# A change to a kernel

A Trainium2 kernel in Tile. Each change is traced through the code before it is run; then its result is given, and at the end why.

## The inputs

From the reference program:

~~~python
D_MODEL = 1024
BATCH = 1
SEQ = 2048
DEPTH = 1
DEC_BATCH = 1
DEC_SEQ = 1024
PAST_LEN = 128
CONV_WIDTH = 512
CONV_KERNEL = 31
N_HEADS = 4
HEAD_DIM = 64
V_DIM = 2 * HEAD_DIM
ATTN_WIDTH = N_HEADS * V_DIM
QK_WIDTH = N_HEADS * 2 * HEAD_DIM
ROPE_THETA = 10000.0
Q_BLOCK = 128
ALPHA = (2.0 * DEPTH) ** 0.25
BETA = (8.0 * DEPTH) ** -0.25
LN_EPS = 1e-5
SPLIT_SIZES = (CONV_WIDTH, CONV_WIDTH, CONV_WIDTH,
               QK_WIDTH, QK_WIDTH, ATTN_WIDTH,
               ATTN_WIDTH,
               D_MODEL, D_MODEL)
IN_WIDTH = sum(SPLIT_SIZES)
SPLIT_POINTS = tuple(int(v) for v in np.cumsum(SPLIT_SIZES)[:-1])
kernel_name = "hybrid_conformer_diffattn_encoder"
_first_inputs = setup_inputs
_narrow_inputs = setup_inputs
~~~

The reference program's inputs, by name, type and shape:

~~~text
x_prompt: float32 [1, 2048, 1024]
x_sample: float32 [1, 1024, 1024]
w_in: float32 [1, 1024, 5632]
b_in: float32 [1, 5632]
conv_dw: float32 [1, 31, 512]
conv_dw_b: float32 [1, 512]
conv_ln_g: float32 [1, 512]
conv_ln_b: float32 [1, 512]
w_conv_proj: float32 [1, 512, 1024]
b_conv_proj: float32 [1, 1024]
lam_q1: float32 [1, 64]
lam_k1: float32 [1, 64]
lam_q2: float32 [1, 64]
lam_k2: float32 [1, 64]
subln_g: float32 [1, 128]
w_attn_o: float32 [1, 512, 1024]
w_out: float32 [1, 1024, 1024]
b_out: float32 [1, 1024]
ln_g: float32 [1, 1024]
ln_b: float32 [1, 1024]
~~~

## The kernel

This version passes the check below. Parts that the changes do not touch are left out, as marked.

~~~python
import math
from collections import defaultdict
from contextlib import ExitStack
import numpy as np
import concourse.bass as bass
import concourse.tile as tile
from concourse import mybir
from concourse._compat import with_exitstack
F32 = mybir.dt.float32
F32R = mybir.dt.float32r
AF = mybir.ActivationFunctionType
ALU = mybir.AluOpType
PSUM = bass.MemoryType.PSUM
DRAM = bass.MemoryType.DRAM
P = 128
DM = 1024
KT = DM // P
CW = 512
CT = CW // P
TAPS = 31
HALO = (TAPS - 1) // 2
NH = 4
HD = 64
TB = 1024
LENS = (2048, 1024)
LAM_INIT = 0.8 - 0.6 * math.exp(-0.3 * 0)
ALPHA = 2.0 ** 0.25
EPS = 1e-5
SCALE = 1.0 / math.sqrt(HD)
KAPPA = 2.0 ** -11
LAGS = (8, 8)
NE = 8
CONV_N = TB + 16
NST = NH * sum(LENS) // P
ROOT_MAX = 1.8446742e19
GLU_A, GLU_B, CGATE, Q, K, V, AGATE, MCONV, MATTN = 0, 2, 4, 6, 8, 10, 12, 14, 18
@with_exitstack
def encoder_kernel(ctx: ExitStack, tc: tile.TileContext, t: dict):
    nc = tc.nc
    const = ctx.enter_context(tc.tile_pool(name="const", bufs=1))
    dram = ctx.enter_context(tc.tile_pool(name="dram", bufs=1, space=DRAM))
    cloads = []
    def cload(name, shape):
        cloads.append((const.tile(shape, F32, name=name), t[name]))
        return cloads[-1][0]
    bin_sb = cload("b_in_cols", [P, 44])
    dw_sb = cload("conv_dw", [P, CT, TAPS])
    cvec = cload("conv_vecs", [P, 3, CT])
# ... lines 49 to 51 left out
    ones_c = const.tile([P, P], F32R, name="ones_c")
    nc.vector.memset(ones_c.bitcast(F32), 1.0 / CW)
    ones1 = const.tile([P, 2], F32R, name="ones1")
    nc.vector.memset(ones1.bitcast(F32), 1.0)
    eps_t = const.tile([P, 1], F32, name="eps_t")
    nc.vector.memset(eps_t, EPS)
    zeros = const.tile([P, HALO], F32, name="zeros")
    nc.vector.memset(zeros, 0.0)
    qd, kd, vd, sd, sr, ud, cgd, agd, mcd, mad, ogd, ssqd, rrd = ([] for _ in range(13))
    for g, L in enumerate(LENS):
        qd.append([dram.tile([2, P, L], F32, name=f"qd{g}_{h}") for h in range(NH)])
        kd.append([dram.tile([2, P, L], F32, name=f"kd{g}_{h}") for h in range(NH)])
        vd.append(dram.tile([2, L // P, P, CW], F32, name=f"vd{g}"))
        sd.append([dram.tile([P, L], F32, name=f"sd{g}_{i}") for i in range(CT)])
        sr.append([dram.tile([P, L], F32, name=f"sr{g}_{i}") for i in range(CT)])
        ud.append([dram.tile([P, L + 2 * HALO], F32, name=f"ud{g}_{i}") for i in range(CT)])
        cgd.append([dram.tile([P, L], F32, name=f"cgd{g}_{i}") for i in range(CT)])
        agd.append([dram.tile([P, L], F32, name=f"agd{g}_{i}") for i in range(CT)])
        mcd.append([dram.tile([P, L], F32, name=f"mcd{g}_{i}") for i in range(KT)])
        mad.append([dram.tile([P, L], F32, name=f"mad{g}_{i}") for i in range(KT)])
        ssqd.append(dram.tile([NH * L // P, P], F32, name=f"ssqd{g}"))
        rrd.append(dram.tile([NH, L], F32, name=f"rrd{g}"))
        ogd.append([dram.tile([P, L], F32, name=f"ogd{g}_{i}") for i in range(NH)])
    def split(pool, tag, src, shape, bufs, lo_engine=None):
        hi = pool.tile(shape, F32R, name=tag + "h", bufs=bufs)
        lo = pool.tile(shape, F32R, name=tag + "l", bufs=bufs)
        nc.scalar.activation(hi, src, AF.Copy)
        (lo_engine or nc.vector).tensor_sub(lo, src, hi.bitcast(F32))
        return hi, lo
    def mm3(ps, a, b, first, last):
        (ah, al), (bh, bl) = a, b
        nc.tensor.matmul(ps, ah, bh, start=first, stop=False)
        nc.tensor.matmul(ps, al, bh, start=False, stop=False)
        nc.tensor.matmul(ps, ah, bl, start=False, stop=last)
    with ExitStack() as st:
        pool = lambda **k: st.enter_context(tc.tile_pool(reuse_waits="tile", **k))
# ... lines 88 to 91 left out
        cv = pool(name="a_cv", bufs=1)
# ... lines 93 to 95 left out
        tick, at = [0], defaultdict(list)
        def later(n, f):
            at[tick[0] + n].append(f)
        def begin_tick():
            for f in at.pop(tick[0], ()):
                f()
        def end_tick(taps):
            pump(taps)
            tick[0] += 1
        def load_raw(src, parts=1):
            raw = ld.tile([P, TB], F32, name="raw")
            for c in halves(parts):
                nc.sync.dma_start(raw[:, c], src[:, c] if parts > 1 else src)
            return raw
        def halves(parts):
            return [slice(i * TB // parts, (i + 1) * TB // parts) for i in range(parts)]
        def w_tiles():
            return [wp.tile([P, KT, 256], F32R, name=n) for n in ("wh", "wl")]
        def split_w(w, k0, k1, raw):
            hi, lo = (x[:, k0:k1] for x in w)
            raw = raw.rearrange("p (k f) -> p k f", f=256)
            nc.scalar.activation(hi, raw, AF.Copy)
            nc.gpsimd.tensor_sub(lo, raw, hi.bitcast(F32))
        class Weights:
            def __init__(self, c):
                self.raw = [load_raw(t["w_in"][c, :, i:i + 4]) for i in (0, 4)]
                self.w = None
            def split(self, i):
                if self.w is None:
                    self.w = w_tiles()
                split_w(self.w, 4 * i, 4 * i + 4, self.raw[i])
        def conv_unit(g, c, t0, t1):
            n = t1 - t0
            u = cv.tile([P, CONV_N + 2 * HALO], F32, name="uc", bufs=2)[:, :n + 2 * HALO]
            nc.sync.dma_start(u, ud[g][c][:, t0:t1 + 2 * HALO])
            acc = cv.tile([P, CONV_N], F32, name="acc", bufs=2)[:, :n]
            yield
            for k in range(TAPS):
                src = u[:, k:k + n]
                if k == 0:
                    nc.vector.tensor_scalar(acc, src, dw_sb[:, c, 0:1], cvec[:, 0, c:c + 1], op0=ALU.mult, op1=ALU.add)
                else:
                    nc.vector.scalar_tensor_tensor(acc, src, dw_sb[:, c, k:k + 1], acc, op0=ALU.mult, op1=ALU.add)
                yield
            nc.sync.dma_start(sr[g][c][:, t0:t1], acc)
        def norm(g, n):
            r = slice(n * 512, (n + 1) * 512)
            xs = [cv.tile([P, 512], F32, name="lx", bufs=CT) for _ in range(CT)]
            for c in range(CT):
                nc.sync.dma_start(xs[c], sr[g][c][:, r])
            tmp = lambda: cv.tile([P, 512], F32, name="lt", bufs=2)
            def sum4(parts):
                a, b = tmp(), tmp()
                nc.gpsimd.tensor_add(a, parts[0], parts[1])
                nc.gpsimd.tensor_add(b, parts[2], parts[3])
                nc.gpsimd.tensor_add(a, a, b)
                return split(cv, "lm", a, [P, 512], 1, nc.gpsimd)
            def mean(parts):
                m = psB.tile([P, 512], F32, name="psB")
                for i, part in enumerate(parts):
                    nc.tensor.matmul(m, ones_c, part, start=i == 0, stop=i == 1)
                return m
            yield 3
            parts = sum4(xs)
            yield 3
            m = mean(parts)
            yield 1
            sq = []
            for x in xs:
                nc.vector.tensor_sub(x, x, m)
                sq.append(cv.tile([P, 512], F32, name="lq", bufs=CT))
                nc.scalar.activation(sq[-1], x, AF.Square)
            yield 1
            parts = sum4(sq)
            yield 3
            m = mean(parts)
            yield 1
            rs = tmp()
            nc.scalar.activation(rs, m, AF.Sqrt, bias=eps_t)
            nc.vector.reciprocal(rs, rs)
            yield 1
            sg = [cv.tile([P, 512], F32, name="lq", bufs=CT) for _ in xs]
            for c, x in enumerate(xs):
                nc.vector.tensor_mul(x, x, rs)
                nc.scalar.activation(sg[c], x, AF.Sigmoid, bias=cvec[:, 2, c:c + 1], scale=cvec[:, 1, c:c + 1])
            yield 1
            for c, x in enumerate(xs):
                nc.vector.tensor_scalar(x, x, cvec[:, 1, c:c + 1], cvec[:, 2, c:c + 1], op0=ALU.mult, op1=ALU.add)
                nc.gpsimd.tensor_mul(x, x, sg[c])
                nc.sync.dma_start(sd[g][c][:, r], x)
            yield 2
        convs, norms = [], []
        def run_norms(it=None):
            if it is None:
                if not norms:
                    return
                it = norm(*norms.pop(0))
            n = next(it, None)
            if n is None:
                normer[0] = False
                start_norm()
            else:
                later(n, lambda: run_norms(it))
        normer = [False]
        def start_norm():
            if norms and not normer[0]:
                normer[0] = True
                later(1, run_norms)
        def pump(n):
            while n and convs:
                g, c, t0, t1, it = convs[0]
                if next(it, "end") == "end":
                    convs.pop(0)
                    if c == CT - 1:
                        done[g] = t1
                        while (normed[g] + 1) * 512 <= t1:
                            norms.append((g, normed[g]))
                            normed[g] += 1
                        start_norm()
                else:
                    n -= 1
        done, normed = [0, 0], [0, 0]
        order = [GLU_B, GLU_A, GLU_B + 1, GLU_A + 1, K, CGATE, K + 1, CGATE + 1, Q, AGATE, Q + 1, AGATE + 1, V, V + 1]
        order += list(range(MCONV, MCONV + 4)) + list(range(MATTN, MATTN + 4))
        def etile():
            return ev.tile([P, TB], F32, name="ev")
        class Block:
            def __init__(self, bi):
                self.bi, (self.g, self.b) = bi, blocks[bi]
                self.xs, self.glub = [], {}
                g, L, p0 = self.g, LENS[self.g], self.b * TB
                self.cos, self.sin = (cv.tile([P, TB], F32, name=n) for n in ("cos", "sin"))
                nc.sync.dma_start(self.cos, t["cos"][:, p0:p0 + TB])
                nc.sync.dma_start(self.sin, t["sin"][:, p0:p0 + TB])
                if self.b == 0:
                    for c in range(CT):
                        nc.sync.dma_start(ud[g][c][:, 0:HALO], zeros)
                        nc.sync.dma_start(ud[g][c][:, HALO + L:], zeros)
        def evac(B, c, j, ps):
            g, f, t0 = B.g, 2 * c + j, B.b * TB
            bias = bin_sb[:, f:f + 1]
            if c in (GLU_B, GLU_B + 1):
                B.glub[j] = s = etile()
                nc.scalar.activation(s, ps, AF.Sigmoid, bias=bias)
            elif c in (GLU_A, GLU_A + 1):
                s = B.glub[j]
                nc.vector.scalar_tensor_tensor(s, ps, bias, s, op0=ALU.add, op1=ALU.mult)
                nc.sync.dma_start(ud[g][2 * (c - GLU_A) + j][:, HALO + t0:HALO + t0 + TB], s)
            elif c in (CGATE, CGATE + 1, AGATE, AGATE + 1):
                s = etile()
                nc.scalar.activation(s, ps, AF.Sigmoid, bias=bias)
                nc.vector.scalar_tensor_tensor(s, ps, bias, s, op0=ALU.add, op1=ALU.mult)
                dst, i = (cgd, 2 * (c - CGATE) + j) if c < AGATE else (agd, 2 * (c - AGATE) + j)
                nc.sync.dma_start(dst[g][i][:, t0:t0 + TB], s)
            elif c >= MCONV:
                s = evm.tile([P, TB], F32, name="evm")
                nc.scalar.activation(s, ps, AF.Sigmoid, bias=bias)
                dst, i = (mcd, 2 * (c - MCONV) + j) if c < MATTN else (mad, 2 * (c - MATTN) + j)
                nc.sync.dma_start(dst[g][i][:, t0:t0 + TB], s)
            else:
                h = 2 * (c - (Q if c < K else K)) + j
                q, sw, qc = etile(), etile(), etile()
                nc.scalar.activation(q, ps, AF.Identity, bias=bias)
                nc.vector.scalar_tensor_tensor(qc, ps, bias, B.cos, op0=ALU.add, op1=ALU.mult)
                for a in range(4):
                    d = a ^ 1
                    nc.sync.dma_start(sw[d * 32:(d + 1) * 32], q[a * 32:(a + 1) * 32])
                def rotate():
                    nc.gpsimd.tensor_mul(sw, sw, B.sin)
                    nc.gpsimd.tensor_add(qc, qc, sw)
                def finish():
                    nc.scalar.activation(sw.bitcast(F32R), qc, AF.Copy)
                    nc.vector.tensor_sub(qc, qc, sw)
                    dst = qd if c < K else kd
                    nc.sync.dma_start(dst[g][h][0, :, t0:t0 + TB], sw)
                    nc.sync.dma_start(dst[g][h][1, :, t0:t0 + TB], qc)
                later(1, rotate)
                later(3, finish)
        def evac_v(B, c, t4, ps):
            o = (c - V) * 256
            vt, vh = etile(), etile()
            vt4, vh4 = (x.rearrange("p (t e) -> p t e", e=256) for x in (vt, vh))
            for i in range(4):
                nc.vector.tensor_add(vt4[:, i], ps[:, i * 256:(i + 1) * 256], bv[:, o:o + 256])
            def finish():
                nc.scalar.activation(vh.bitcast(F32R), vt, AF.Copy)
                nc.vector.tensor_sub(vt, vt, vh)
                for i, x in enumerate((vh4, vt4)):
                    r = B.b * 8 + t4 * 4
                    nc.sync.dma_start(vd[B.g][i, r:r + 4, :, o:o + 256].rearrange("t p e -> p t e"), x)
            later(1, finish)
        def load_x(raw, parts=1):
            hi = xp.tile([P, TB], F32R, name="xh")
            lo = xp.tile([P, TB], F32R, name="xl")
            for c in halves(parts):
                nc.scalar.activation(hi[:, c], raw[:, c], AF.Copy)
                nc.vector.tensor_sub(lo[:, c], raw[:, c], hi.bitcast(F32)[:, c])
            return hi, lo
        def mm(B, ps, w, j, k):
            for a, x in ((0, 0), (0, 1), (1, 0)):
                for n in range(2):
                    nc.tensor.matmul(ps[:, n * 512:(n + 1) * 512], w[a][:, k, j * P:(j + 1) * P],
                                     B.xs[k][x][:, n * 512:(n + 1) * 512],
                                     start=k == 0 and a == 0 and x == 0, stop=k == KT - 1 and a == 1)
        blocks = [(0, 0), (0, 1), (1, 0)]
        seq = [(bi, c) for bi in range(len(blocks)) for c in order]
        warm = cv.tile([P, 1], F32, name="warm")
        bv = cv.tile([P, CW], F32, name="bv")
        neglam, lscale, kscale, thr, epsl, gsub = (const.tile([P, 1], F32, name=n) for n in
                                                   ("neglam", "lscale", "kscale", "thr", "epsl", "gsub"))
        def lambdas():
            lprod = cv.tile([P, 2, HD], F32, name="lprod")
            nc.vector.tensor_mul(lprod, lamv[:, 0:4:2, :], lamv[:, 1:4:2, :])
            lsum = const.tile([P, 2], F32, name="lsum")
            nc.vector.reduce_sum(lsum, lprod, axis=mybir.AxisListType.X)
            nc.vector.tensor_scalar_min(lsum, lsum, 85.0)
            lexp = const.tile([P, 2], F32, name="lexp")
# ... lines 313 to 325 left out
            nc.vector.tensor_scalar_mul(gsub, subg, 1.0 - LAM_INIT)
        eng = mybir.EngineType
        with tc.manual_schedule(engines={eng.PE, eng.DVE, eng.Activation, eng.Pool}):
            nc.scalar.activation(warm, eps_t, AF.Sigmoid)
            ws, xs = [w_tiles()], []
            with tc.manual_schedule(engines={eng.SP}):
                for k in range(KT):
                    if k % 4 == 0:
                        raw = ld.tile([P, TB], F32, name="raw")
                    part = raw[:, k % 4 * 256:(k % 4 + 1) * 256]
                    nc.sync.dma_start(part, t["w_in"][order[0], :, k])
                    split_w(ws[0], k, k + 1, part)
                    parts = 1 if k else 2
                    xs.append(load_x(load_raw(t["xT"][0, :, k, :], parts), parts))
                nxt_w = Weights(order[1])
                B = Block(0)
# ... lines 342 to 344 left out
            lamv = cv.tile([P, 4, HD], F32, name="lam")
            nc.scalar.dma_start(lamv, bass.AP(tensor=t["lam"].tensor, offset=t["lam"].offset, ap=[[0, P], [HD, 4], [1, HD]]))
            nc.sync.dma_start(bv, bass.AP(tensor=t["b_v"].tensor, offset=t["b_v"].offset, ap=[[0, P], [1, CW]]))
            later(5, lambdas)
            for si, (bi, c) in enumerate(seq):
                w = ws.pop(0)
                last, first = c == order[-1], c == order[0]
                rate = (2, 2, 3)[bi]
                coming = nxt_w
                def prepare_w(i):
                    global_next = si + 2
                    if coming is not None:
                        coming.split(i)
                        if i == 1:
                            ws.append(coming.w)
                            return Weights(seq[global_next][1]) if global_next < len(seq) else None
                    return None
                made = [None]
                def step(i):
                    begin_tick()
                    if i < 2:
                        made[0] = prepare_w(i)
                if c in (V, V + 1):
                    for t4 in range(TB // P // 4):
                        ps = psA.tile([P, TB], F32, name="psA")
# ... lines 370 to 379 left out
                elif last or first:
                    nxt = []
                    raws = [load_raw(t["xT"][bi + 1, :, k, :]) for k in range(2)] if last and bi + 1 < len(blocks) else []
                    def next_x():
                        k = len(nxt)
                        nxt.append(load_x(raws[k]))
                        if k + 2 < KT:
                            raws.append(load_raw(t["xT"][bi + 1, :, k + 2, :]))
                    pss = [psA.tile([P, TB], F32, name="psA") for _ in range(2)]
                    for i in range(4):
                        step(i)
                        if raws:
                            for _ in range(1 if i == 0 else 2):
                                next_x()
                        for k in (2 * i, 2 * i + 1):
# ... lines 395 to 399 left out
                        end_tick(0 if raws else rate)
                    if raws:
                        next_x()
                        B = Block(bi + 1)
                        B.xs = nxt
                else:
                    for j in range(2):
                        ps = psA.tile([P, TB], F32, name="psA")
# ... lines 408 to 415 left out
                if c == GLU_A + 1:
                    t0, t1 = {(0, 0): (0, TB - 16), (0, 1): (TB - 16, 2 * TB), (1, 0): (0, TB)}[B.g, B.b]
                    convs += [(B.g, i, t0, t1, conv_unit(B.g, i, t0, t1)) for i in range(CT)]
            while at or convs or norms:
                begin_tick()
                end_tick(3)
    stats = const.tile([P, NST], F32, name="stats")
    col0 = [h * LENS[0] // P for h in range(NH)], [NH * LENS[0] // P + h * LENS[1] // P for h in range(NH)]
    def factors(g, pool, ps):
        n = NH * LENS[g] // P
        s0, s1, f = (pool.tile([NH * 16, P], F32, name=x, bufs=1)[:n] for x in ("ssq", "rs0", "fac"))
        nc.sync.dma_start(s0, ssqd[g])
        nc.tensor.transpose(ps[:n, :P], stats[:, col0[g][0]:col0[g][0] + n], ident)
        nc.vector.reciprocal(s1, ps[:n, :P])
        for _ in range(2):
            nc.vector.scalar_tensor_tensor(s0, s1, 1.0 / KAPPA, s0, op0=ALU.mult, op1=ALU.mult)
        nc.vector.tensor_scalar(f, s0, 1.0 / P, epsl[:n], op0=ALU.mult, op1=ALU.add)
        nc.vector.reciprocal(f, f)
        nc.vector.tensor_scalar(s0, s0, thr[:n], lscale[:n], op0=ALU.is_le, op1=ALU.mult)
        nc.vector.tensor_mul(s1, s1, s0)
        nc.scalar.activation(f, f, AF.Sqrt)
        nc.vector.tensor_mul(f, f, s1)
        nc.sync.dma_start(rrd[g].rearrange("h (t q) -> (h t) q", q=P), f)
    class Rows:
        def __init__(self, g, b):
            self.g, self.b, self.t0 = g, b, b * 512
            self.ins, self.gates, self.m, self.x, self.st = {"u": [], "o": []}, [], [], [], []
    def prepare(R, kind):
        g, r = R.g, slice(R.t0, R.t0 + 512)
        dst = R.ins[kind]
        loaded = []
        for i in range(CT + 2):
# ... lines 448 to 455 left out
            if i < CT:
# ... lines 457 to 459 left out
                loaded.append([cin.tile([P, 512], F32, name=n, bufs=2) for n in ("x1", "x2", "rb")[:len(src)]])
# ... lines 461 to 465 left out
    cw = ctx.enter_context(tc.tile_pool(name="c_w", bufs=1, reuse_waits="tile"))
    wres = {n: [cw.tile([P, CT, DM], F32R, name=n + x) for x in "hl"] for n in ("w_conv_proj", "w_attn_o")}
    with ExitStack() as st:
        pool = lambda **k: st.enter_context(tc.tile_pool(reuse_waits="tile", **k))
# ... lines 470 to 474 left out
        kvp = kv_stack.enter_context(tc.tile_pool(name="b_kv", bufs=2, side="right", reuse_waits="tile"))
# ... lines 476 to 478 left out
        class Head:
            def __init__(self, g, h):
                self.km, self.vv = {}, {}
                for hf in range(LENS[g] // 1024):
                    r = slice(hf * 1024, (hf + 1) * 1024)
                    for c in range(2):
                        self.km[c, hf] = kk = kvp.tile([P, 1024], F32R, name="km", bufs=6)
                        for i in range(2):
                            nc.sync.dma_start(kk.bitcast(F32)[i * HD:(i + 1) * HD], kd[g][h][i, c * HD:(c + 1) * HD, r])
                for hf in range(LENS[g] // 1024):
                    for i in range(2):
                        self.vv[hf, i] = vx = vp.tile([P, 8, P], F32R, name="vv")
                        nc.sync.dma_start(vx.bitcast(F32), vd[g][i, hf * 8:hf * 8 + 8, :, h * P:(h + 1) * P]
                                          .rearrange("t p e -> p t e"))
        class Pair:
            def __init__(self, g, h, qp):
                self.g, self.h, self.qp, self.L = g, h, qp, LENS[g]
                self.steps, self.lag = self.L // 256, LAGS[g]
                self.at, self.e, self.mx = 10 ** 6, {}, {}
                self.col = col0[g][h] + 2 * qp
            def load(self, head):
                self.km, self.vv = head.km, head.vv
                self.qt = []
                for c in range(2):
                    for i in range(2):
                        qq = kvp.tile([P, 256], F32R, name=f"qq{c}{i}", bufs=2)
                        for r in range(2):
                            nc.sync.dma_start(qq.bitcast(F32)[r * HD:(r + 1) * HD, :],
                                              qd[self.g][self.h][i, c * HD:(c + 1) * HD, self.qp * 256:self.qp * 256 + 256])
                        self.qt.append(qq)
        def score(p, j, c, hf):
            if hf == 0:
                if c == 0 or p.L == 2048:
                    p.tile = ep.tile([P, 2048], F32, name="e")
                p.e[j, c] = p.tile[:, c * p.L % 2048:][:, :p.L]
                p.mx[j, c] = sm.tile([P, 2], F32, name="mx")
            mx = p.mx[j, c]
            s = psS.tile([P, 1024], F32, name="s")
# ... lines 517 to 523 left out
        def soften(p, j, c):
            nh = p.L // 1024
            e = p.e[j, c]
            if c == 0:
                sc = stats[:, p.col + j:p.col + j + 1]
            else:
                sc = sm.tile([P, 1], F32, name="ssum")
            nc.scalar.activation(e, e, AF.Exp, bias=p.mx[j, c][:, nh - 1:nh], scale=-1.0, accum_out=sc)
            return sc
        def combine(p, j, sc):
            e, e0 = p.e[j, 1], p.e[j, 0]
            cc = sm.tile([P, 1], F32, name="cc")
            nc.vector.reciprocal(cc, sc)
            nc.gpsimd.tensor_mul(cc, cc, stats[:, p.col + j:p.col + j + 1])
            nc.gpsimd.tensor_scalar(e, e, cc, neglam, op0=ALU.mult, op1=ALU.mult)
            nc.gpsimd.tensor_add(e0, e0, e)
        def turn(p, kg):
            tp = psT.tile([P, 512], F32, name="tp").rearrange("p (a b) -> p a b", a=2)
            for i in range(2):
                for j in range(2):
                    kt = kg * 2 + i
                    nc.tensor.transpose(tp[:, i, j * P:(j + 1) * P], p.e[j, 0][:, kt * P:(kt + 1) * P], ident)
            ah = ap_.tile([P, 2, 256], F32R, name="ah")
            nc.scalar.activation(ah, tp, AF.Copy)
            return tp, ah
        def rest(tp, ah):
            al = ap_.tile([P, 2, 256], F32R, name="al")
            nc.vector.tensor_sub(al, tp, ah.bitcast(F32))
            return al
        def product(p, kg, ah, al):
            if kg == 0:
                p.ops = psO.tile([P, 512], F32, name="ops")
            for i in range(2):
                kt = kg * 2 + i
                mm3(p.ops[:, :256], (p.vv[kt // 8, 0][:, kt % 8], p.vv[kt // 8, 1][:, kt % 8]), (ah[:, i], al[:, i]), kt == 0, kt == p.L // P - 1)
        def squares(p):
            ot = sm.tile([P, 256], F32, name="ot", bufs=1)
            nc.scalar.activation(ot, p.ops[:, :256], AF.Copy)
            nc.sync.dma_start(ogd[p.g][p.h][:, p.qp * 256:p.qp * 256 + 256], ot)
            yield
            sq = sm.tile([P, 256], F32, name="sq", bufs=1)
            nc.scalar.activation(sq, ot, AF.Square, scale=kscale)
            yield
            p.sq = split(sm, "sq", sq, [P, 256], 1, nc.gpsimd)
            yield
        def sums(p, ps):
            row = sm.tile([1, 256], F32, name="row", bufs=1)
            for i in range(2):
                nc.tensor.matmul(ps.ops[0:1, 256:512], ones1[:, :1], p.sq[i], start=i == 0, stop=i == 1)
            nc.scalar.activation(row, ps.ops[0:1, 256:512], AF.Copy)
            c = p.col - col0[p.g][0]
            nc.sync.dma_start(ssqd[p.g][c:c + 2].rearrange("a b -> (a b)").unsqueeze(0), row)
            if p is pairs[NH * LENS[0] // 256 - 1]:
                late[now + 4].append(lambda: factors(0, sm, psT.tile([P, 512], F32, name="tp")))
        def resident():
            for n, (hi, lo) in wres.items():
                for k in range(CT):
                    for c in (slice(i, i + 256) for i in range(0, DM, 256)):
                        raw = sm.tile([P, 256], F32, name="wraw", bufs=1)
                        nc.sync.dma_start(raw, t[n][:, k, c])
                        yield
                        nc.scalar.activation(hi[:, k, c], raw, AF.Copy)
                        nc.gpsimd.tensor_sub(lo[:, k, c], raw, hi[:, k, c].bitcast(F32))
# ... lines 587 to 591 left out
        eng = mybir.EngineType
        with tc.manual_schedule(engines={eng.PE, eng.DVE, eng.Activation, eng.Pool}):
# ... lines 594 to 599 left out
            while todo or ready or before or mid or late:
# ... lines 601 to 617 left out
                        def f(p=p, j=j, c=c, now=now):
                            sc = soften(p, j, c)
                            if c == 1:
                                def f():
                                    combine(p, j, sc)
                                    live[0] -= p.L == 2048
                                late[now + 2].append(f)
# ... lines 625 to 653 left out
                if not todo and cin is None:
                    kv_stack.close()
                    cin = cin_stack.enter_context(tc.tile_pool(name="c_in", bufs=2, side="right", reuse_waits="tile"))
# ... lines 657 to 661 left out
    with ExitStack() as st:
        pool = lambda **k: st.enter_context(tc.tile_pool(reuse_waits="tile", **k))
# ... lines 664 to 668 left out
        def bload(name):
            s = bp.tile([P, DM], F32, name=name + "_b")
            nc.sync.dma_start(s, bass.AP(tensor=t[name].tensor, offset=t[name].offset, ap=[[0, P], [1, DM]]))
            return s
        def load_gates(R, f):
            r = slice(R.t0, R.t0 + 512)
            R.gates.append([io.tile([P, 512], F32, name=n, bufs=3) for n in ("mc", "ma")])
            for x, d in zip(R.gates[-1], (mcd, mad)):
                nc.sync.dma_start(x, d[R.g][f][:, r])
        def merge(R, meanwhile):
            for f in range(KT):
# ... lines 680 to 682 left out
                for n, src in (("w_conv_proj", R.ins["u"]), ("w_attn_o", R.ins["o"])):
                    y.append(psY.tile([P, 512], F32, name="y"))
# ... lines 685 to 695 left out
        def load_residual(R, tt):
            r0 = (0 if R.g == 0 else LENS[0]) + R.t0 + tt * P
            R.x.append(io.tile([P, DM], F32, name="xr", bufs=4))
            nc.sync.dma_start(R.x[tt], t["x"][r0:r0 + P, :])
        def residual(R, tt):
            nc.vector.scalar_tensor_tensor(R.x[tt], R.x[tt], ALPHA, bo, op0=ALU.mult, op1=ALU.add)
            R.st.append(io.tile([P, 2, 6], F32, name="bst", bufs=4))
        def finish(R, tt, parts=1):
            x, mv = R.x[tt], io.tile([P, 4], F32, name="mv", bufs=4)
            nc.vector.bn_aggr(mv[:, 0:2], R.st[tt])
            nc.vector.scalar_tensor_tensor(x, x, mv[:, 0:1], lg, op0=ALU.subtract, op1=ALU.mult)
            nc.scalar.activation(mv[:, 2:3], mv[:, 1:2], AF.Sqrt, bias=eps_t)
            nc.vector.reciprocal(mv[:, 3:4], mv[:, 2:3])
            for i in range(parts):
                c = slice(i * DM // parts, (i + 1) * DM // parts)
                nc.vector.scalar_tensor_tensor(x[:, c], x[:, c], mv[:, 3:4], lb[:, c], op0=ALU.mult, op1=ALU.add)
                nc.sync.dma_start(t["y"][R.g][R.t0 + tt * P:R.t0 + (tt + 1) * P, c], x[:, c])
        def add(R, n, tt, z):
            c = slice(n * 512, (n + 1) * 512)
            nc.vector.tensor_add(R.x[tt][:, c], R.x[tt][:, c], z)
            nc.vector.bn_stats(R.st[tt][:, n], R.x[tt][:, c])
        def w_piece(n, k, pool, tag, bufs, raw="zraw"):
            raw = cin.tile([P, 512], F32, name=raw, bufs=2)
            nc.sync.dma_start(raw, t["w_out"][:, k, n * 512:(n + 1) * 512])
            return split(pool, tag, raw, [P, 512], bufs, nc.gpsimd)
        order = [(n, k) for _ in rows for n in range(2) for k in range(KT)][:-KT]
        coming = []
        def next_piece():
            if order:
                coming.append(w_piece(*order.pop(0), io, "z", 3))
        def project(R, n, meanwhile):
            zs = [psZ.tile([P, 512], F32, name="z") for _ in range(4)]
            for k in range(KT):
                w = coming.pop(0)
                for tt in range(4):
                    mm3(zs[tt], [m[:, tt * P:(tt + 1) * P] for m in R.m[k]], w, k == 0, k == KT - 1)
                next_piece()
                for f in meanwhile[k:k + 1]:
                    f()
            for tt in range(4):
                add(R, n, tt, zs[tt])
        last = []
        def last_piece():
            k = len(last)
            last.append(w_piece(1, k, (cin, mp)[k // 4], "uo"[k // 4], 4, "x1"))
        def project_last(R):
            for tt in range(4):
                z = psZ.tile([P, 512], F32, name="z")
                for k in range(KT):
                    mm3(z, [m[:, tt * P:(tt + 1) * P] for m in R.m[k]], last[k], k == 0, k == KT - 1)
                add(R, 1, tt, z)
                finish(R, tt, 1 + tt // 3)
# ... lines 748 to 755 left out
        for R, nxt in zip(rows, rows[1:] + [None]):
            merge(R, meanwhile)
            if R is rows[0]:
                factors(1, io, psY.tile([P, 512], F32, name="y"))
# ... lines 760 to 770 left out
def _rope_tables():
    pos = np.arange(2048, dtype=np.float32)
    inv = (np.float32(1.0) / np.power(np.float32(10000.0), np.arange(0, HD, 2, dtype=np.float32) / np.float32(HD)))
    ang = (pos[None, :] * inv.astype(np.float32)[:, None]).astype(np.float32)
    c, s = np.cos(ang), np.sin(ang)
    cos = np.concatenate([c, c, c, c], axis=0)
    sin = np.concatenate([-s, s, -s, s], axis=0)
    return np.ascontiguousarray(cos, np.float32), np.ascontiguousarray(sin, np.float32)
def kernel(x_prompt, x_sample, w_in, b_in, conv_dw, conv_dw_b, conv_ln_g, conv_ln_b, w_conv_proj, b_conv_proj,
           lam_q1, lam_k1, lam_q2, lam_k2, subln_g, w_attn_o, w_out, b_out, ln_g, ln_b):
    import concourse.bacc as _bacc
    from concourse.bass_utils import run_bass_kernel_spmd as _run
    f = lambda a: np.ascontiguousarray(np.asarray(a))
    x = np.concatenate([f(x_prompt)[0], f(x_sample)[0]], axis=0)
    cos, sin = _rope_tables()
    cols = lambda v: v.reshape(-1, P).T
    host = {
        "xT": x.reshape(3, TB, KT, P).transpose(0, 3, 2, 1),
        "x": x,
        "w_in": f(w_in)[0].reshape(KT, P, 22, 256).transpose(2, 1, 0, 3),
        "b_in_cols": cols(f(b_in)[0]),
        "b_v": f(b_in)[0][2560:3072].reshape(1, CW),
        "conv_dw": f(conv_dw)[0].T.reshape(CT, P, TAPS).transpose(1, 0, 2),
        "conv_vecs": np.stack([cols(f(v)[0]) for v in (conv_dw_b, conv_ln_g, conv_ln_b)], axis=1),
        "w_conv_proj": f(w_conv_proj)[0].reshape(CT, P, DM).transpose(1, 0, 2),
        "b_conv_proj": cols(f(b_conv_proj)[0]),
        "lam": np.concatenate([f(lam_q1), f(lam_k1), f(lam_q2), f(lam_k2)], axis=0).reshape(1, 4, HD),
        "subln_g": f(subln_g)[0].reshape(P, 1),
        "w_attn_o": f(w_attn_o)[0].reshape(NH, P, DM).transpose(1, 0, 2),
        "w_out": f(w_out)[0].reshape(KT, P, DM).transpose(1, 0, 2),
        "b_out": f(b_out), "ln_g": f(ln_g), "ln_b": f(ln_b),
        "cos": cos, "sin": sin, "ident": np.eye(P, dtype=np.float32),
    }
    nc = _bacc.Bacc("TRN2", target_bir_lowering=False, num_devices=1, dynamic_dma_scratch_size=1024)
    arrays, t = {}, {}
    for name, a in host.items():
        a = np.ascontiguousarray(a)
        arrays["in_" + name] = a
        t[name] = nc.dram_tensor("in_" + name, a.shape, mybir.dt.from_np(a.dtype), kind="ExternalInput").ap()
    t["y"] = [nc.dram_tensor(f"out_{g}", (L, DM), F32, kind="ExternalOutput").ap() for g, L in enumerate(LENS)]
    with tile.TileContext(nc, schedule_with_timeline_sim=True) as tc:
        encoder_kernel(tc, t)
    r = _run(nc, [arrays], core_ids=[0])
    return tuple(r.results[0][f"out_{g}"].reshape(1, L, DM) for g, L in enumerate(LENS))
~~~

## The check

Each version is built for the chip and then run in the instruction-level simulator with its race detector on. The run must end, and the outputs must be finite and agree with the reference within bounds. A version can fail by a data race, a semaphore race, a deadlock, NaN or inf, wrong values, a read of memory that it has not written, or a refusal by the build. The simulator fills memory that was never written with NaN and refuses most reads of bytes that still belong to an earlier tile. Tile gives a tile its slot at its first write; tiles of one tag take their slots in the order in which the code first writes them, while other ready work may be reordered; a deadlock over slots is found when the kernel is built.

## Change 1, to the kernel above

~~~diff
--- before.py
+++ after.py
@@ -72,6 +72,7 @@
         ssqd.append(dram.tile([NH * L // P, P], F32, name=f"ssqd{g}"))
         rrd.append(dram.tile([NH, L], F32, name=f"rrd{g}"))
         ogd.append([dram.tile([P, L], F32, name=f"ogd{g}_{i}") for i in range(NH)])
+    wld = [dram.tile([P, KT, 256], F32, name=f"wld{c}") for c in range(22)]
     def split(pool, tag, src, shape, bufs, lo_engine=None):
         hi = pool.tile(shape, F32R, name=tag + "h", bufs=bufs)
         lo = pool.tile(shape, F32R, name=tag + "l", bufs=bufs)
@@ -111,33 +112,46 @@
             return [slice(i * TB // parts, (i + 1) * TB // parts) for i in range(parts)]
         def w_tiles():
             return [wp.tile([P, KT, 256], F32R, name=n) for n in ("wh", "wl")]
-        def split_w(w, k0, k1, raw):
+        def split_w(w, k0, k1, raw, low=True):
             hi, lo = (x[:, k0:k1] for x in w)
             raw = raw.rearrange("p (k f) -> p k f", f=256)
             nc.scalar.activation(hi, raw, AF.Copy)
-            nc.gpsimd.tensor_sub(lo, raw, hi.bitcast(F32))
+            if low:
+                nc.gpsimd.tensor_sub(lo, raw, hi.bitcast(F32))
         class Weights:
-            def __init__(self, c):
+            def __init__(self, c, kept):
+                self.c, self.kept = c, kept
                 self.raw = [load_raw(t["w_in"][c, :, i:i + 4]) for i in (0, 4)]
                 self.w = None
             def split(self, i):
                 if self.w is None:
                     self.w = w_tiles()
-                split_w(self.w, 4 * i, 4 * i + 4, self.raw[i])
-        def conv_unit(g, c, t0, t1):
-            n = t1 - t0
-            u = cv.tile([P, CONV_N + 2 * HALO], F32, name="uc", bufs=2)[:, :n + 2 * HALO]
-            nc.sync.dma_start(u, ud[g][c][:, t0:t1 + 2 * HALO])
-            acc = cv.tile([P, CONV_N], F32, name="acc", bufs=2)[:, :n]
-            yield
-            for k in range(TAPS):
-                src = u[:, k:k + n]
-                if k == 0:
-                    nc.vector.tensor_scalar(acc, src, dw_sb[:, c, 0:1], cvec[:, 0, c:c + 1], op0=ALU.mult, op1=ALU.add)
-                else:
-                    nc.vector.scalar_tensor_tensor(acc, src, dw_sb[:, c, k:k + 1], acc, op0=ALU.mult, op1=ALU.add)
-                yield
-            nc.sync.dma_start(sr[g][c][:, t0:t1], acc)
+                    if self.kept:
+                        nc.sync.dma_start(self.w[1].bitcast(F32), wld[self.c])
+                split_w(self.w, 4 * i, 4 * i + 4, self.raw[i], not self.kept)
+                if i == 1 and not self.kept:
+                    later(2, lambda: nc.sync.dma_start(wld[self.c], self.w[1].bitcast(F32)))
+        class Conv:
+            def __init__(self, g, c, t0, t1):
+                self.g, self.c, self.t0, self.t1, self.left, self.primed = g, c, t0, t1, TAPS, False
+                self.it = self.taps()
+            def prime(self):
+                self.primed = True
+                n = self.t1 - self.t0 + 2 * HALO
+                self.u = cv.tile([P, CONV_N + 2 * HALO], F32, name="uc", bufs=2)[:, :n]
+                nc.sync.dma_start(self.u, ud[self.g][self.c][:, self.t0:self.t0 + n])
+            def taps(self):
+                n, c = self.t1 - self.t0, self.c
+                self.acc = acc = cv.tile([P, CONV_N], F32, name="acc", bufs=2)[:, :n]
+                for k in range(TAPS):
+                    src = self.u[:, k:k + n]
+                    if k == 0:
+                        nc.vector.tensor_scalar(acc, src, dw_sb[:, c, 0:1], cvec[:, 0, c:c + 1], op0=ALU.mult, op1=ALU.add)
+                    else:
+                        nc.vector.scalar_tensor_tensor(acc, src, dw_sb[:, c, k:k + 1], acc, op0=ALU.mult, op1=ALU.add)
+                    yield
+            def store(self):
+                nc.sync.dma_start(sr[self.g][self.c][:, self.t0:self.t1], self.acc)
         def norm(g, n):
             r = slice(n * 512, (n + 1) * 512)
             xs = [cv.tile([P, 512], F32, name="lx", bufs=CT) for _ in range(CT)]
@@ -155,9 +169,9 @@
                 for i, part in enumerate(parts):
                     nc.tensor.matmul(m, ones_c, part, start=i == 0, stop=i == 1)
                 return m
-            yield 3
+            yield 2
             parts = sum4(xs)
-            yield 3
+            yield 2
             m = mean(parts)
             yield 1
             sq = []
@@ -167,7 +181,7 @@
                 nc.scalar.activation(sq[-1], x, AF.Square)
             yield 1
             parts = sum4(sq)
-            yield 3
+            yield 2
             m = mean(parts)
             yield 1
             rs = tmp()
@@ -182,7 +196,10 @@
             for c, x in enumerate(xs):
                 nc.vector.tensor_scalar(x, x, cvec[:, 1, c:c + 1], cvec[:, 2, c:c + 1], op0=ALU.mult, op1=ALU.add)
                 nc.gpsimd.tensor_mul(x, x, sg[c])
-                nc.sync.dma_start(sd[g][c][:, r], x)
+            def store():
+                for c, x in enumerate(xs):
+                    nc.sync.dma_start(sd[g][c][:, r], x)
+            later(2, store)
             yield 2
         convs, norms = [], []
         def run_norms(it=None):
@@ -201,22 +218,35 @@
             if norms and not normer[0]:
                 normer[0] = True
                 later(1, run_norms)
+        def finished(g, c, t1):
+            if c < CT - 1:
+                return
+            while (normed[g] + 1) * 512 <= t1:
+                norms.append((g, normed[g]))
+                normed[g] += 1
+            start_norm()
         def pump(n):
             while n and convs:
-                g, c, t0, t1, it = convs[0]
-                if next(it, "end") == "end":
+                u = convs[0]
+                if u.left == TAPS and not u.primed:
+                    u.prime()
+                    return
+                next(u.it)
+                u.left -= 1
+                n -= 1
+                if u.left == TAPS - 14 and len(convs) > 1:
+                    convs[1].prime()
+                if not u.left:
                     convs.pop(0)
-                    if c == CT - 1:
-                        done[g] = t1
-                        while (normed[g] + 1) * 512 <= t1:
-                            norms.append((g, normed[g]))
-                            normed[g] += 1
-                        start_norm()
-                else:
-                    n -= 1
-        done, normed = [0, 0], [0, 0]
-        order = [GLU_B, GLU_A, GLU_B + 1, GLU_A + 1, K, CGATE, K + 1, CGATE + 1, Q, AGATE, Q + 1, AGATE + 1, V, V + 1]
-        order += list(range(MCONV, MCONV + 4)) + list(range(MATTN, MATTN + 4))
+                    later(2, u.store)
+                    later(3, lambda u=u: finished(u.g, u.c, u.t1))
+        normed = [0, 0]
+        glu = [GLU_B, GLU_A, GLU_B + 1, GLU_A + 1]
+        others = [K, CGATE, K + 1, CGATE + 1, Q, AGATE, Q + 1, AGATE + 1, V, V + 1]
+        merges = [*range(MCONV, MCONV + 4), *range(MATTN, MATTN + 4)]
+        orders = [glu + others + merges] * 2 + [glu + merges + [K, CGATE, K + 1, CGATE + 1, Q, V, Q + 1, V + 1, AGATE, AGATE + 1]]
+        def taps_of(bi, c):
+            return 2 if bi == 0 or c in (K, K + 1, Q, Q + 1) else 4 if bi == 2 and c >= MCONV else 3
         def etile():
             return ev.tile([P, TB], F32, name="ev")
         class Block:
@@ -240,37 +270,38 @@
             elif c in (GLU_A, GLU_A + 1):
                 s = B.glub[j]
                 nc.vector.scalar_tensor_tensor(s, ps, bias, s, op0=ALU.add, op1=ALU.mult)
-                nc.sync.dma_start(ud[g][2 * (c - GLU_A) + j][:, HALO + t0:HALO + t0 + TB], s)
+                later(1, lambda: nc.sync.dma_start(ud[g][2 * (c - GLU_A) + j][:, HALO + t0:HALO + t0 + TB], s))
             elif c in (CGATE, CGATE + 1, AGATE, AGATE + 1):
                 s = etile()
                 nc.scalar.activation(s, ps, AF.Sigmoid, bias=bias)
                 nc.vector.scalar_tensor_tensor(s, ps, bias, s, op0=ALU.add, op1=ALU.mult)
                 dst, i = (cgd, 2 * (c - CGATE) + j) if c < AGATE else (agd, 2 * (c - AGATE) + j)
-                nc.sync.dma_start(dst[g][i][:, t0:t0 + TB], s)
+                later(1, lambda: nc.sync.dma_start(dst[g][i][:, t0:t0 + TB], s))
             elif c >= MCONV:
                 s = evm.tile([P, TB], F32, name="evm")
                 nc.scalar.activation(s, ps, AF.Sigmoid, bias=bias)
                 dst, i = (mcd, 2 * (c - MCONV) + j) if c < MATTN else (mad, 2 * (c - MATTN) + j)
-                nc.sync.dma_start(dst[g][i][:, t0:t0 + TB], s)
+                later(1, lambda: nc.sync.dma_start(dst[g][i][:, t0:t0 + TB], s))
             else:
                 h = 2 * (c - (Q if c < K else K)) + j
-                q, sw, qc = etile(), etile(), etile()
-                nc.scalar.activation(q, ps, AF.Identity, bias=bias)
+                sn, sw, qc = etile(), etile(), etile()
+                nc.vector.scalar_tensor_tensor(sn, ps, bias, B.sin, op0=ALU.add, op1=ALU.mult)
                 nc.vector.scalar_tensor_tensor(qc, ps, bias, B.cos, op0=ALU.add, op1=ALU.mult)
-                for a in range(4):
-                    d = a ^ 1
-                    nc.sync.dma_start(sw[d * 32:(d + 1) * 32], q[a * 32:(a + 1) * 32])
-                def rotate():
-                    nc.gpsimd.tensor_mul(sw, sw, B.sin)
-                    nc.gpsimd.tensor_add(qc, qc, sw)
+                def swap():
+                    for a in range(4):
+                        d = a ^ 1
+                        nc.sync.dma_start(sw[d * 32:(d + 1) * 32], sn[a * 32:(a + 1) * 32])
                 def finish():
                     nc.scalar.activation(sw.bitcast(F32R), qc, AF.Copy)
                     nc.vector.tensor_sub(qc, qc, sw)
+                def store():
                     dst = qd if c < K else kd
                     nc.sync.dma_start(dst[g][h][0, :, t0:t0 + TB], sw)
                     nc.sync.dma_start(dst[g][h][1, :, t0:t0 + TB], qc)
-                later(1, rotate)
+                later(1, swap)
+                later(2, lambda: nc.gpsimd.tensor_add(qc, qc, sw))
                 later(3, finish)
+                later(4, store)
         def evac_v(B, c, t4, ps):
             o = (c - V) * 256
             vt, vh = etile(), etile()
@@ -280,10 +311,12 @@
             def finish():
                 nc.scalar.activation(vh.bitcast(F32R), vt, AF.Copy)
                 nc.vector.tensor_sub(vt, vt, vh)
+            def store():
                 for i, x in enumerate((vh4, vt4)):
                     r = B.b * 8 + t4 * 4
                     nc.sync.dma_start(vd[B.g][i, r:r + 4, :, o:o + 256].rearrange("t p e -> p t e"), x)
             later(1, finish)
+            later(2, store)
         def load_x(raw, parts=1):
             hi = xp.tile([P, TB], F32R, name="xh")
             lo = xp.tile([P, TB], F32R, name="xl")
@@ -298,7 +331,7 @@
                                      B.xs[k][x][:, n * 512:(n + 1) * 512],
                                      start=k == 0 and a == 0 and x == 0, stop=k == KT - 1 and a == 1)
         blocks = [(0, 0), (0, 1), (1, 0)]
-        seq = [(bi, c) for bi in range(len(blocks)) for c in order]
+        seq = [(bi, c) for bi in range(len(blocks)) for c in orders[bi]]
         warm = cv.tile([P, 1], F32, name="warm")
         bv = cv.tile([P, CW], F32, name="bv")
         neglam, lscale, kscale, thr, epsl, gsub = (const.tile([P, 1], F32, name=n) for n in
@@ -325,7 +358,7 @@
             nc.vector.tensor_scalar_max(epsl, epsl, 1e-35)
             nc.vector.tensor_scalar_mul(gsub, subg, 1.0 - LAM_INIT)
         eng = mybir.EngineType
-        with tc.manual_schedule(engines={eng.PE, eng.DVE, eng.Activation, eng.Pool}):
+        with tc.manual_schedule(engines={eng.PE, eng.DVE, eng.Activation, eng.Pool, eng.SP}):
             nc.scalar.activation(warm, eps_t, AF.Sigmoid)
             ws, xs = [w_tiles()], []
             with tc.manual_schedule(engines={eng.SP}):
@@ -333,11 +366,11 @@
                     if k % 4 == 0:
                         raw = ld.tile([P, TB], F32, name="raw")
                     part = raw[:, k % 4 * 256:(k % 4 + 1) * 256]
-                    nc.sync.dma_start(part, t["w_in"][order[0], :, k])
+                    nc.sync.dma_start(part, t["w_in"][seq[0][1], :, k])
                     split_w(ws[0], k, k + 1, part)
                     parts = 1 if k else 2
                     xs.append(load_x(load_raw(t["xT"][0, :, k, :], parts), parts))
-                nxt_w = Weights(order[1])
+                nxt_w = Weights(seq[1][1], False)
                 B = Block(0)
                 B.xs = xs
             for x, src in cloads:
@@ -345,11 +378,18 @@
             lamv = cv.tile([P, 4, HD], F32, name="lam")
             nc.scalar.dma_start(lamv, bass.AP(tensor=t["lam"].tensor, offset=t["lam"].offset, ap=[[0, P], [HD, 4], [1, HD]]))
             nc.sync.dma_start(bv, bass.AP(tensor=t["b_v"].tensor, offset=t["b_v"].offset, ap=[[0, P], [1, CW]]))
+            later(2, lambda w=ws[0]: nc.sync.dma_start(wld[seq[0][1]], w[1].bitcast(F32)))
             later(5, lambdas)
+            raws = []
+            def load_next_x():
+                raws.append(etile())
+                nc.sync.dma_start(raws[-1], t["xT"][bi + 1, :, len(raws) - 1, :])
             for si, (bi, c) in enumerate(seq):
                 w = ws.pop(0)
-                last, first = c == order[-1], c == order[0]
-                rate = (2, 2, 3)[bi]
+                pos = orders[bi].index(c)
+                left, first = len(orders[bi]) - 1 - pos if bi + 1 < len(blocks) else 99, pos == 0
+                last = left == 0
+                rate = taps_of(bi, c)
                 coming = nxt_w
                 def prepare_w(i):
                     global_next = si + 2
@@ -357,13 +397,15 @@
                         coming.split(i)
                         if i == 1:
                             ws.append(coming.w)
-                            return Weights(seq[global_next][1]) if global_next < len(seq) else None
+                            return Weights(seq[global_next][1], seq[global_next][0] > 0) if global_next < len(seq) else None
                     return None
                 made = [None]
                 def step(i):
                     begin_tick()
                     if i < 2:
                         made[0] = prepare_w(i)
+                    if left in (1, 2) and len(raws) < 7:
+                        load_next_x()
                 if c in (V, V + 1):
                     for t4 in range(TB // P // 4):
                         ps = psA.tile([P, TB], F32, name="psA")
@@ -379,16 +421,14 @@
                             end_tick(rate)
                 elif last or first:
                     nxt = []
-                    raws = [load_raw(t["xT"][bi + 1, :, k, :]) for k in range(2)] if last and bi + 1 < len(blocks) else []
                     def next_x():
-                        k = len(nxt)
-                        nxt.append(load_x(raws[k]))
-                        if k + 2 < KT:
-                            raws.append(load_raw(t["xT"][bi + 1, :, k + 2, :]))
+                        nxt.append(load_x(raws[len(nxt)]))
+                        if len(raws) < KT:
+                            load_next_x()
                     pss = [psA.tile([P, TB], F32, name="psA") for _ in range(2)]
                     for i in range(4):
                         step(i)
-                        if raws:
+                        if last:
                             for _ in range(1 if i == 0 else 2):
                                 next_x()
                         for k in (2 * i, 2 * i + 1):
@@ -397,9 +437,10 @@
                         if i == 3:
                             for j in range(2):
                                 later(1, lambda B=B, c=c, j=j, ps=pss[j]: evac(B, c, j, ps))
-                        end_tick(0 if raws else rate)
-                    if raws:
+                        end_tick(1 if last else rate)
+                    if last:
                         next_x()
+                        raws.clear()
                         B = Block(bi + 1)
                         B.xs = nxt
                 else:
@@ -413,12 +454,13 @@
                                 later(1, lambda B=B, c=c, j=j, ps=ps: evac(B, c, j, ps))
                             end_tick(rate)
                 nxt_w = made[0] if made[0] is not None else None
-                if c == GLU_A + 1:
+                if c in (GLU_A, GLU_A + 1):
                     t0, t1 = {(0, 0): (0, TB - 16), (0, 1): (TB - 16, 2 * TB), (1, 0): (0, TB)}[B.g, B.b]
-                    convs += [(B.g, i, t0, t1, conv_unit(B.g, i, t0, t1)) for i in range(CT)]
+                    units = [Conv(B.g, i, t0, t1) for i in ((0, 1) if c == GLU_A else (2, 3))]
+                    later(2, lambda units=units: convs.extend(units))
             while at or convs or norms:
                 begin_tick()
-                end_tick(3)
+                end_tick(4)
     stats = const.tile([P, NST], F32, name="stats")
     col0 = [h * LENS[0] // P for h in range(NH)], [NH * LENS[0] // P + h * LENS[1] // P for h in range(NH)]
     def factors(g, pool, ps):
@@ -774,7 +816,7 @@
     ang = (pos[None, :] * inv.astype(np.float32)[:, None]).astype(np.float32)
     c, s = np.cos(ang), np.sin(ang)
     cos = np.concatenate([c, c, c, c], axis=0)
-    sin = np.concatenate([-s, s, -s, s], axis=0)
+    sin = np.concatenate([s, -s, s, -s], axis=0)
     return np.ascontiguousarray(cos, np.float32), np.ascontiguousarray(sin, np.float32)
 def kernel(x_prompt, x_sample, w_in, b_in, conv_dw, conv_dw_b, conv_ln_g, conv_ln_b, w_conv_proj, b_conv_proj,
            lam_q1, lam_k1, lam_q2, lam_k2, subln_g, w_attn_o, w_out, b_out, ln_g, ln_b):
~~~

### Trace

1. The hunks in order.
 - `wld`: 22 new DRAM tiles `[P, KT, 256]` F32.
 - `split_w`/`Weights`: `low` flag. Low halves are stored to `wld` in block 0 and loaded from it afterwards. Tags `wh`, `wl`.
 - `Conv` replaces `conv_unit`: tags `uc`, `acc` (bufs 2), with a separate prime and store.
 - `norm`: yields of 2, stores of `x` two ticks later.
 - `finished`, `pump`, `orders`, `taps_of`: new queueing and a new third order.
 - `evac`, `evac_v`: stores deferred; rotation becomes multiply, then swap, then add.
 - SP joins `manual_schedule`.
 - Main loop: seven x loads into tag `ev`; `left`, `last`, `raws`; convs queued in two halves.
 - `_rope_tables`: sine signs swapped.

2. Who writes `wld` before the first load? `Weights(seq[1][1], False)` and the argument `seq[global_next][0] > 0` keep chunks 1 to 21 unkept. Chunk 0 has its own `later(2, lambda w=ws[0]: ...)`. Chunk 22 (block 1, GLU_B) is made at si=20 and loads `wld[0]` at si=21, step 0; the store ran at tick 2. The third order has 4 + 8 + 10 = 22 distinct chunks, and its entries look up `wld[self.c]` by chunk, not by position. Every load has a writer.

3. Does the `wl` store outlive its slot? For si, `split(1)` runs at step 1 and `later(2, ...)` fires at step 3, where the ordinary branches have four steps. That tile feeds si+1 and its slot is wanted again only at si+2. For chunk 0 the store is at tick 2 and replacement starts at tick 4. With two slots the store precedes the replacement. The lambda holds `self`, so no late rebinding applies.

4. Operand form of the loaded low half: `self.w[1].bitcast(F32)` and `wld[self.c]` are both `[P, 8, 256]` F32. The bytes came from an F32R-output subtraction, so the copy is exact. `km` is likewise filled by DMA through a bitcast. In the kept case `split_w` writes only `hi`; nothing overwrites `lo`.

5. Rotation. Old: `sw[d] = q[a]`, then times sin[d], with signs -,+,-,+. New: `sn[a] = q[a]*sin'[a]`, then `sw[d] = sn[a]`, so sin'[a] must equal sin[a^1], which is +,-,+,-. The table is `[s, -s, s, -s]`. Frequencies are the same in all four groups. The values agree up to rounding. The new DVE instruction has one PSUM input (`ps`) and `B.sin` in SBUF; the Trainium skill (PSUM page) allows one tensor input from PSUM.

6. Order of the rotation: evac T, swap T+1, add T+2, finish T+3, store T+4. Each touches data of the previous one, and Tile adds the waits. The closures are over locals of `evac`, and `B=B` binds the block. Block 1's cos and sin loads follow all K and Q evacuations of block 0.

7. With SP in program order, can an SP instruction wait for something later? Every tag must have a free slot before a new first write. `ev` during K: at T `sn0`, `qc0`; at T+1 `sw0`; at T+2 `sn1`, `qc1` beside `sw0`, `qc0`; at T+3 `sw1`. At T+4 the store was queued by `later(4)` before the next evac was appended, so it runs first. The peak is 5, no more than the old three-at-once sequence needed.

8. The x loads in `ev`. At left=2 four loads, at left=1 three (`len(raws) < 7`). Only merges, which use `evm`, are evacuated there, since V+1 is at position 13 and left=2 is position 19. The eighth load follows `load_x(raws[0])`. Thus seven slots suffice. The `ev` slot count is on an omitted line, unchanged; the limit of seven fits it, but it cannot be confirmed.

9. Count of `next_x`: 1+2+2+2 in the loop and one after, 8 in all. Indices `len(raws) - 1` go 0 to 7. `bi` is read when called, within the same iteration. `raws.clear()` precedes the next block. Block 2 has `left = 99`, so no load addresses `xT[3]`, and its last chunk takes the ordinary branch.

10. `evm`: in the last chunk both evacuations run in one tick and both stores one tick later. Without a wait that needs two `evm` slots. The pool's count is omitted. A single slot would make the second evacuation wait for the first one's store, so this remains a small risk rather than a finding.

11. `coming.split(0)` and `coming.split(1)` read both old raws before `Weights(...)` loads two more, so two slots suffice.

12. Conv data. GLU_A's last evac is queued at tick T and runs at T+1; its store is at T+2. After the loop `tick` is T+1, so `later(2, ...)` extends `convs` at T+3, and `prime` comes after. GLU_A writes `ud` 0 and 1, GLU_A+1 writes 2 and 3, matching `(0, 1)` and `(2, 3)`. Block (0,0) reads columns up to 1008+30=1038; 15+1024=1039 are written. Block (0,1) reads 1008 to 2078, the full width. Halo zeros come from `Block`.

13. Pump: an unprimed head is primed and returns. After 14 taps `left` is 17 and the neighbour is primed, once. `next(u.it)` runs 31 times for 31 yields, so no StopIteration occurs. `uc` holds the current and next unit. `acc` of unit n is stored 2 ticks after its end; unit n+2 begins at least 7 ticks later. `units=units` and `u=u` bind correctly.

14. Norm: stores of `sr` at +2, `finished` at +3, norm at +4. t1=1008 releases norm 0; t1=2048 releases 1 to 3, so all four channels are written. Within norm, `store` is appended to tick+2 before the resume of `run_norms`, and the next norm starts a tick later: the four `lx` slots are free. `lq`, `lt` and `lm` keep their program order.

15. End: `while at or convs or norms` keeps going while deferred `finished` or store entries are in `at`, so no store is dropped. `lambdas` is partly omitted; it runs at tick 5, after its loads in program order.

16. Forecast: no fault follows from the printed lines. The riskiest new access is the seven-deep x prefetch in `ev` under an ordered SP queue, closed by `len(raws) < 7` and the eighth load placed after `load_x(raws[len(nxt)])`. If something fails, slot counts on omitted lines would make it a deadlock. The version is expected to pass.

Verdict before the run: it passes the check (chance of passing: 83 in 100).

### Result

The version passed the check. It also gave the right result on a Trainium2 chip.

## Why change 1 passed

A near version produced NaN or inf:

~~~text
NonfiniteError: wld2_178 has 262144 nan elements, 100%
~~~

From that version to this one:

~~~diff
--- before.py
+++ after.py
@@ -379,4 +379,5 @@
             nc.scalar.dma_start(lamv, bass.AP(tensor=t["lam"].tensor, offset=t["lam"].offset, ap=[[0, P], [HD, 4], [1, HD]]))
             nc.sync.dma_start(bv, bass.AP(tensor=t["b_v"].tensor, offset=t["b_v"].offset, ap=[[0, P], [1, CW]]))
+            later(2, lambda w=ws[0]: nc.sync.dma_start(wld[seq[0][1]], w[1].bitcast(F32)))
             later(5, lambdas)
             raws = []
~~~

The weakest place is the saved low half of the very first weight chunk. Chunks made by `Weights(..., False)` store theirs through `if i == 1 and not self.kept`, but the first chunk is split directly with `split_w(ws[0], k, k + 1, part)` and never becomes a `Weights` object. Its chunk number is `GLU_B`, which is 2. Block 1 starts with the same chunk number. Two chunks before it, at si=20, `Weights(seq[global_next][1], seq[global_next][0] > 0)` makes a kept object for that number, and at si=21 `nc.sync.dma_start(self.w[1].bitcast(F32), wld[self.c])` reads `wld[2]`.

The only writer is `later(2, lambda w=ws[0]: ...)`. It fires at tick 2, after `split_w` has filled `wl`, and before its slot can be rewritten, which is at tick 4 at the earliest. The near version differs by exactly that line. Its message names `wld2_178` with 262144 NaN elements, 100%: 128 x 8 x 256, the whole tile, never written.

The deciding rule is that every chunk read back must have been stored under its own number; the code shows the reads and the writers, and the check's statement that unwritten memory is filled with NaN explains the message. The passing version also gave the right result on the chip; no chip run of the near version is shown.

The trace in hindsight. Step 2 decided it: it found the separate store that gives the first chunk a writer, the exact line the near version lacks. Step 2 is false where it says the chunk "loads `wld[0]` at si=21": `GLU_B` is 2, so the load reads `wld[2]`, as the message's name confirms; the pairing of writer and reader still holds. Step 3's timing recounts correctly: store at tick 2, replacement from tick 4. Step 16 ranked the x prefetch as riskiest, while the demonstrated break is at the store. Steps 3, 8, 10 and 11 rested on slot counts in left-out lines, and step 15 on partly omitted `lambdas`; the build and run settle that these counts cause no deadlock here.

To carry over. When a change replaces recomputation by a copy saved on the first pass, list every item read back and find its store, above all an item that start-up code prepares outside the common class.
